# A trunk of dilated attention followed by a state-space layer

A Trainium2 kernel in Tile, and a series of changes to it. Each change is traced through the code, then its result is given.

The attention part runs 24 units, eight head pairs times three dilation groups, as a software pipeline in which iteration m projects unit m, scores unit m-1 and finishes unit m-2. Queries and keys come from seven block products per unit, in the order 0, 1, 5, 6, 4, 3, 2, whose weight blocks `difference` and `weights` form in place in two `wraw` tiles and `weights` splits into high and low parts in `w` tiles. Softmax pieces pass through `lg`, `pst`, `ph` and `pso` tiles into an `O` tile per group, and `merge` combines the three groups of a pair on Pool while later units run. Each call in the loop that issues work, except `merge_load`, goes through `step`, a `Program`, and `IN_ORDER` names PE, Activation, DVE and Pool as the engines that keep code order. Data and slot dependences between engines and DMAs become semaphore waits that the scheduler derives from tile accesses.

## The inputs

The reference program's inputs, by name, type and shape:

~~~text
x: float32 [1, 1024, 1024]
rel_bias: float32 [32, 16]
attn_pre_norm: float32 [1, 1024]
attn_w_in: float32 [1, 1024, 10240]
attn_w_out: float32 [1, 1024, 1024]
attn_post_norm: float32 [1, 1024]
ssm_pre_norm: float32 [1, 1024]
ssm_w_in: float32 [1, 1024, 2048]
ssm_a_re: float32 [1, 64, 64]
ssm_a_im: float32 [1, 64, 64]
ssm_log_dt: float32 [1, 64]
ssm_b_re: float32 [1, 64, 64, 16]
ssm_b_im: float32 [1, 64, 64, 16]
ssm_c_re: float32 [1, 64, 16, 64]
ssm_c_im: float32 [1, 64, 16, 64]
ssm_d: float32 [1, 1024]
ssm_w_glu: float32 [1, 1024, 1024]
ssm_b_glu: float32 [1, 1024]
ssm_w_out: float32 [1, 1024, 1024]
ssm_post_norm: float32 [1, 1024]
~~~

## The kernel

This version passes the check below. Parts that the changes do not touch are left out, as marked.

~~~python
import math
from contextlib import ExitStack
import numpy as np
import concourse.bass as bass
import concourse.tile as tile
from concourse import mybir
F32 = mybir.dt.float32
F32R = mybir.dt.float32r
I32 = mybir.dt.int32
AF = mybir.ActivationFunctionType
ALU = mybir.AluOpType
PSUM = bass.MemoryType.PSUM
DRAM = bass.MemoryType.DRAM
P = 128
S = 1024
D = 1024
KT = 8
H = 512
NEG = -1.0e30
EPS = 1e-6
AHEAD = 600
EARLY = 4
IDLE = 6
K_GATED = (4, 5, 6, 0, 1, 2, 3, 7)
K_ORDER = tuple(range(8))
ORD = (1, 4, 8)
DIL = (1, 4, 16)
def f32(ap):
    return ap.bitcast(F32)
HEADS = (slice(0, 64), slice(64, 128))
IN_ORDER = tuple(getattr(mybir.EngineType, x) for x in ("PE", "Activation", "DVE", "Pool"))
class Halves:
    def __init__(self, low, high):
        self.parts = low, high
    def __getitem__(self, at):
        p, k, cols = at
        if isinstance(k, slice):
            return self.parts[k.start // 4][p, :, cols]
        return self.parts[k // 4][p, k % 4, cols]
class Ctx:
    def slot(self, name, dt=F32, tag=None):
        self.turn ^= 1
        tag = tag or "ab"[self.turn]
        return self.ring.tile([P, H], dt, tag=tag, name=name, bufs={"a": 3, "b": 4}[tag])
def rstd(c, ss):
    nc = c.nc
    v = c.small.tile([P, 1], F32, tag="vv", name="vv")
    sh = c.small.tile([P, 1], I32, tag="rs_i", name="rs_i")
    y = c.small.tile([P, 1], F32, tag="rs_y", name="rs_y")
    t = c.small.tile([P, 1], F32, tag="rs_t", name="rs_t")
# ... lines 51 to 61 left out
def split(c, hi, lo, src, scale=None, engine=None):
# ... lines 63 to 66 left out
    else:
        nc.scalar.activation(hi, src, AF.Copy, scale=scale)
        nc.vector.scalar_tensor_tensor(lo, src, scale, f32(hi), op0=ALU.mult, op1=ALU.subtract)
def load_w(c, src):
    nc = c.nc
    with c.tc.high_priority(AHEAD):
        raw = c.wraw.tile([P, KT * P], F32, tag="wraw", name="wraw")
        nc.sync.dma_start(raw, src)
        hi, lo = (c.wsp.tile([P, KT * P], F32R, tag="w", name=n) for n in ("whi", "wlo"))
        c.last_lo = split(c, hi, lo, raw, engine=c.w_engine).ins
    return hi, lo
def proj_part(c, ps, w, h, ks, first=True):
# ... lines 79 to 82 left out
    for m, (k, n) in enumerate(order):
        nc.tensor.matmul(ps, w[n == 2][:, k * P:k * P + P], h[n == 1][:, k, :], start=first and k == 0 and m == 0,
                         stop=m == len(order) - 1 and k == KT - 1, skip_group_check=True)
def proj_half(c, w, h):
    pool, tag = ((c.psj, "psj"), (c.pst, "pst"))[c.banks % 2]
    c.banks += c.wide
    ps = pool.tile([P, H], F32, tag=tag, name="psj")
    proj_part(c, ps, w, h, range(KT))
    return ps
def transpose_half(c, xn):
    ps = c.pst.tile([P, H], F32, tag="pst", name="pst")
    for j in range(4):
        c.nc.tensor.transpose(ps[:, j * P:(j + 1) * P], xn[:, j * P:(j + 1) * P], c.ident)
    return ps.rearrange("p (k n) -> p k n", k=4)
class Behind:
    def __init__(self, c):
        self.c, self.last = c, None
    def __call__(self, make):
        if self.last is None:
            i = make()
        else:
            with self.c.tc.issue_after(self.last):
                i = make()
        self.last = i.ins
def square(c, i, x, sq):
    ss = c.squares[i] = c.small.tile([P, 1], F32, tag="ss", name="ss")
    return c.nc.scalar.activation(sq, x, AF.Square, accum_out=ss)
def first_row(c, x, x1, sq, grow, pgs, h, splits):
# ... lines 111 to 123 left out
    for b in range(2):
        ps = transpose_half(c, x[:, b * H:b * H + H])
        ks = slice(b * 4, b * 4 + 4)
        act(lambda: nc.scalar.copy(hh[:, ks, 0:P], ps))
        dve(lambda: nc.vector.tensor_tensor(hl[:, ks, 0:P], ps, f32(hh[:, ks, 0:P]), op=ALU.subtract))
        act(splits[1 + b][0])
        splits[1 + b][1]()
# ... lines 131 to 133 left out
def norm_transpose0(c, i, x, sq, grow, h, cols):
    nc = c.nc
    if i not in c.squares:
        square(c, i, x, sq)
    r = rstd(c, c.squares.pop(i))
# ... lines 139 to 145 left out
def norm_transpose1(c, x, gcol, h, cols):
    nc = c.nc
    ss = c.small.tile([P, 2], F32, tag="ss", name="ss")
# ... lines 149 to 160 left out
def bias_rows(c, a):
    nc = c.nc
    re = c.cst.tile([33, 16], F32, name="relx")
    nc.sync.dma_start(re[0:32, :], a["rel_bias"])
    nc.vector.memset(re[32:33, :], NEG)
    for g in range(3):
        oh, vec = c.slot("oneh"), c.slot("vec")
        nc.sync.dma_start(oh[0:33, 0:384], a["onehot"][:, g * 384:(g + 1) * 384])
        ps = c.pst.tile([P, H], F32, tag="pst", name="psb")
# ... lines 170 to 172 left out
def load_bias(c, p, g):
    t = c.attn.tile([P, 2, 256], F32, tag="T", name="T", bufs=1)
    at = 0 if g < 2 else P
    src = bass.AP(c.vec_dr.tensor, c.vec_dr.offset + (g * 16 + 2 * p) * 384 + at, [[1, P], [384, 2], [1, 256 - at]])
    c.nc.sync.dma_start(t[:, :, at:256], src)
    return t
def evac_q(c, ps, g, t0, q):
    n = ps.shape[1] // ORD[g]
    at = (S - t0) // ORD[g] - n
    hi, lo = (t.rearrange("p (r l) -> p r l", r=ORD[g])[:, :, at:at + n] for t in q)
    split(c, hi, lo, ps.rearrange("p (l r) -> p r l", r=ORD[g])[:, :, ::-1], 0.125)
def evac_k(c, ps, g, t0, k):
    n = ps.shape[1] // ORD[g]
    at = t0 // ORD[g]
    hi, lo = (t.rearrange("p (r l) -> p r l", r=ORD[g])[:, :, at:at + n] for t in k)
    split(c, hi, lo, ps.rearrange("p (l r) -> p r l", r=ORD[g]))
def first_values(c, a, rows):
    nc = c.nc
    wh, wl = ([c.vslot(2 * n + b, F32R) for b in range(2)] for n in range(2))
    def parts(n):
        hi, lo = (w[n // 2][:, n % 2 * 2:n % 2 * 2 + 2] for w in (wh, wl))
        engine = nc.gpsimd if n % 2 else nc.vector
        return (lambda: nc.scalar.copy(hi, c.raw_first[n]),
                lambda: engine.tensor_tensor(lo, c.raw_first[n], f32(hi), op=ALU.subtract))
    c.squares = {}
    c.behind = behind = rows(0, [parts(n) for n in range(4)])
    done = [behind]
    for i in range(8):
# ... lines 201 to 207 left out
        ps = ps_pool.tile([P, H], F32, tag=tag, name="psv")
# ... lines 209 to 219 left out
ACC = (0, 0, 2, 1, 2, 1, 1)
class Quads:
    def __init__(self, c):
        nc = c.nc
        self.c = c
        def part(th, kh):
            return [t.parts[kh] for t in c.h[th]]
        add, sub = ALU.add, ALU.subtract
        def tt(o, x, y, op):
            nc.vector.tensor_tensor(o, x, y, op=op)
        def parts(slots, t):
            hi, lo = (c.vslot(s, F32R) for s in slots)
            split(c, hi, lo, t)
            return hi, lo
# ... lines 234 to 251 left out
        t2, t3 = c.vslot(2, F32), c.vslot(3, F32)
        self.sums = [t2[:, 0:2], t2[:, 2:4], t3[:, 0:2]]
        self.tmp = t3[:, 2:4].rearrange("p a x -> p (a x)")
        c.forms = self.rows
# ... lines 256 to 258 left out
    def quad(self, raw, order, product, banks, use):
        c, nc = self.c, self.c.nc
        b11, b12, b21, b22 = raw
        n = b11.shape[2]
        tmp = self.tmp[:, 0:4 * n].rearrange("p (k x) -> p k x", k=4)
        def sub(o, x, y):
            nc.vector.tensor_tensor(o, x, y, op=ALU.subtract)
            return o
        def weights(i):
            with c.tc.high_priority(AHEAD):
                if i == 0:
                    x = b11
                elif i in (1, 2):
                    x = (b21, b22)[i - 1]
                elif i == 5:
                    sub(b11, b12, b11)
                    x = sub(tmp, b22, b11)
                elif i == 6:
                    x = sub(b12, b22, b12)
                elif i == 4:
                    x = b11
                else:
                    x = sub(b21, b21, tmp)
                hi, lo = (c.wsp.tile([P, KT * P], F32R, tag="w", name=t)[:, 0:4 * n].rearrange("p (k x) -> p k x", k=4)
                          for t in ("whi", "wlo"))
                split(c, hi, lo, x)
            return hi, lo
        accs = [None] * 3
        for i in order:
            w = weights(i)
            if accs[ACC[i]] is None:
                accs[ACC[i]] = banks(ACC[i])
            acc = accs[ACC[i]]
            product(i, self.rows[i], w, acc)
            self.done += 1
            for job in self.jobs.get(self.done, ()):
                job()
            with c.tc.high_priority(AHEAD):
                for b, ps in enumerate(acc):
                    p1, u2, u3 = (self.at(s, b) for s in self.sums)
                    if i == 0:
                        nc.scalar.copy(p1, ps)
# ... lines 301 to 312 left out
    def values(self, a, ch):
# ... lines 314 to 320 left out
        def banks(n):
            pool, tag = ((c.psj, "psj"), (c.psl, "psl"), (c.pso, "pso"))[n]
            return [pool.tile([P, 2, 256], F32, tag=tag, name="psq") for _ in range(2)]
        def product(i, r, w, acc):
            for t in range(4):
                o = acc[t // 2][:, t % 2]
                ts = slice(t * P, t * P + P)
                for k in range(4):
                    for n, (x, y) in enumerate(((0, 0), (0, 1), (1, 0))):
                        nc.tensor.matmul(o, r[x][:, k, ts], w[y][:, k, :], skip_group_check=True,
                                         start=i in (0, 4, 5) and t % 2 == k == n == 0, stop=k == 3 and n == 2)
        def use(th, nh, b, t):
            off = c.v_dr.offset + ((g * 2 + hf) * S + (4 * th + 2 * b) * P) * H + 256 * nh
            dst = bass.AP(c.v_dr.tensor, off, [[H, P], [P * H, 2], [1, 256]])
            nc.sync.dma_start(dst, t.rearrange("p (i x) -> p i x", i=2))
        self.at = lambda s, b: s[:, b]
        self.quad(quarters, [0, 1, 5, 6, 4, 3, 2], product, banks, use)
def gates(c, a, h, es):
    nc = c.nc
# ... lines 340 to 352 left out
def v_phase(c, a, rows):
# ... lines 354 to 359 left out
    scr = c.wraw.tile([P, D], F32, tag="wraw", name="scr")
# ... lines 361 to 369 left out
def ms_col(g, n, h, qt):
    return (n * 16 + h * 8 + 7 - qt, n * 16 + h * 8 + (qt ^ 1), n * 16 + h * 8 + qt)[g]
def out_tile(c, g, O):
    if not c.compact:
        c.compact = [c.outs.tile([64] + s, F32, name=f"cm{n}")
                     for n, s in enumerate(([3, 2, 32], [3, 32], [2, 32]))]
    if len(O) == g:
        O.append(c.outs.tile([P, S], F32, tag="O", name=f"O{g}", bufs=4))
    return O[g]
class Unit:
    def __init__(self, c, m):
        self.c = c
        self.p, self.g = divmod(m, 3)
        self.first = m == 0
        self.w = {}
        self.pt, self.ph, self.lg, self.po = {}, {}, {}, {}
    def load(self, w_in):
        c = self.c
        with c.tc.high_priority(AHEAD):
            raw = []
            for n in range(2):
                t = c.wraw.tile([P, KT * P], F32, tag="wraw", name="wraw")
                c.nc.sync.dma_start(t, w_in[(3 * n + self.g) * 8 + self.p])
                raw.append([t[:, x * H:x * H + H] for x in range(2)])
        (self.b11, self.b21), (self.b12, self.b22) = raw
    def difference(self):
        self.c.nc.vector.tensor_tensor(self.b12, self.b22, self.b12, op=ALU.subtract)
    def weights(self, i):
        c = self.c
        b11, b21, b12, b22 = self.b11, self.b21, self.b12, self.b22
        one, two = c.nc.vector, c.nc.vector if self.first else c.nc.gpsimd
        if i == 5:
            one.tensor_tensor(b11, b12, b11, op=ALU.add)
        src = {0: b11, 1: b21, 5: b11, 6: b12, 4: b11, 3: b21, 2: b22}[i]
        w = self.w[i] = c.wsp.tile([P, 2, H], F32R, tag="w", name="wqk")
        c.last_lo = split(c, w[:, 0], w[:, 1], src, engine=two).ins
        if i == 5:
            two.tensor_tensor(b21, b21, b11, op=ALU.subtract)
            two.tensor_tensor(b11, b22, b11, op=ALU.subtract)
    def product(self, i):
        c = self.c
        if i == 0:
            self.X = c.psx.tile([P, H], F32, tag="x", name="x")
        elif i in (1, 4):
            self.Y = c.psy.tile([P, H], F32, tag="y", name="y")
# ... lines 415 to 417 left out
        for m, (b, x, y) in enumerate(order):
            c.nc.tensor.matmul(ps, w[:, y, b * P:b * P + P], rows[x][:, b, :], start=i in (0, 1, 4) and m == 0,
                               stop=m == len(order) - 1, skip_group_check=True)
    def sums(self, i):
        c, nc, g = self.c, self.c.nc, self.g
        if i == 0:
# ... lines 424 to 438 left out
    def keys_of(self, ps):
        return ps.rearrange("p (l r) -> p r l", r=ORD[self.g])
    def queries_of(self, ps):
        return self.keys_of(ps)[:, :, ::-1]
    def qk(self, i):
        c, g = self.c, self.g
        if i == 1:
            self.q, self.k = ([c.attn.tile([P, S], F32R, tag=x + y, name=x + y, bufs=1) for y in "hl"] for x in "qk")
# ... lines 447 to 455 left out
    def load_v(self, n):
        c, p, g = self.c, self.p, self.g
        vp = self.vp = c.attn.tile([P, 4, P], F32, tag="vp", name="vp", bufs=1)
        o = ORD[g]
        off = c.v_dr.offset + (g * 2 + p // 4) * S * H + p % 4 * P
        parts = (((vp, 4 * n * P, P),), ((vp[:, 0::2], 2 * n, 1), (vp[:, 1::2], o * P + 2 * n, 1)), ((vp, 4 * n, 1),))[g]
        for dst, at, step in parts:
            src = bass.AP(c.v_dr.tensor, off + at * H, [[o * H, P], [step * H, dst.shape[1]], [1, P]])
            c.nc.sync.dma_start(dst, src)
        if n == 0:
            self.bt = load_bias(c, p, g)
    def split_v(self, n):
        c, vp = self.c, self.vp
        if n == 0:
            self.v = c.attn.tile([P, KT, 2, P], F32R, tag="vs", name="vs", bufs=1)
# ... lines 471 to 475 left out
    def logits(self, n):
# ... lines 477 to 484 left out
        if u == 0 and js[0] == 0:
            self.ms = c.small.tile([P, 32], F32, tag="ms", name="ms")
        (qh, ql), (kh, kl) = self.q, self.k
        psl = c.psa.tile([P, 2, H], F32, tag="psl", name="psl")
        piece = c.attn.tile([P, 4 * 256], F32, tag="lg", name="lg", bufs=4).rearrange("p (h j w) -> p h j w", h=2, j=len(js))
# ... lines 490 to 498 left out
        for j, o, qs, ks in parts:
            for i, (x, y) in enumerate(((qh, kl), (ql, kh), (qh, kh))):
                for h in range(2):
                    nc.tensor.matmul(psl[:, h, o], x[HEADS[h], qs], y[HEADS[h], ks],
                                            start=j == js[0] and i == 0, stop=i == 2, skip_group_check=True)
        for j, o, _, _ in parts:
            w = o.stop - o.start
# ... lines 506 to 510 left out
    def exps(self, u, x):
        c, g, ms = self.c, self.g, self.ms
        if x == 0:
            self.nm = c.small.tile([P, 2, 4], F32, tag="nm", name="nm")
# ... lines 515 to 522 left out
    def transposed(self, u, blocks):
        c = self.c
        pt = c.pst.tile([P, H], F32, tag="pst", name="pt")
        for n, (h, j, part) in enumerate(blocks):
            c.nc.tensor.transpose(pt[:, n * P:(n + 1) * P], self.lg[u, j][:, h, part * P:part * P + P], c.ident)
        return pt, P * len(blocks)
    def split_weights(self, u, x):
        c = self.c
        parts = []
        for pt, wd in self.pt.pop((u, x)):
            t = c.attn.tile([P, 2, H], F32R, tag="ph", name="ph", bufs=2)
# ... lines 534 to 545 left out
    def T(self, u, x):
        if self.g == 2:
            self.pt[u, x] = [self.transposed(u, [(h, 2 * x + n, 0) for n in range(2) for h in range(2)])]
        else:
            self.pt[u, x] = [self.transposed(u, [(x, j, part) for _, _, parts in bank for j, part in parts])
                             for bank in self.banks(u)]
    def PV(self, u, x):
        c, nc = self.c, self.c.nc
        weights, vs = self.ph.pop((u, x)), self.v
        if self.g == 2:
            hi, lo = weights[0]
            po = c.pso.tile([P, 2, 2, P], F32, tag="pso", name="pso")
            jobs = [(po[:, n].rearrange("p h q -> p (h q)"), vs[:, 4 * u + 2 * x + n, y], w[:, 256 * n:256 * n + 256])
                    for n in range(2) for y, w in ((0, hi), (0, lo), (1, hi))]
        else:
            po = c.pso.tile([P, H], F32, tag="pso", name="pso")
            jobs = []
            for bank, ws in zip(self.banks(u), weights):
                at = 0
                for kb, col, parts in bank:
# ... lines 566 to 571 left out
        self.po[u, x] = po
    def store(self, u, x):
        c, nc, g = self.c, self.c.nc, self.g
        po, out = self.po.pop((u, x)), out_tile(c, g, c.outputs[self.p])
        if g == 2:
            for h in range(2):
                dst = out[HEADS[h], (2 * u + x) * 256:(2 * u + x) * 256 + 256].rearrange("p (r n) -> p r n", r=2)
                (nc.scalar.copy, nc.vector.tensor_copy)[h](dst, po[HEADS[h], :, h, ::-1])
            return
        rows = HEADS[x]
        if g == 0:
            dst = out[rows].rearrange("p (i n) -> p i n", i=8)[:, :, 64 - 64 * u:128 - 64 * u]
            fr = [po[y, ::-1].rearrange("p (n i) -> p i n", i=8) for y in HEADS]
        else:
            dst = out[rows].rearrange("p (b r n) -> p r b n", b=2, r=4)[:, 2 * u:2 * u + 2]
            fr = [po[y].rearrange("p (r l) -> p r l", r=2)[:, :, ::-1].rearrange("p r (n b) -> p r b n", b=2) for y in HEADS]
        nc.scalar.copy(dst, fr[0])
        nc.vector.tensor_tensor(dst, dst, fr[1], op=ALU.add)
def put_ms(c, g, ms):
    nc = c.nc
    pt = c.pst.tile([P, H], F32, tag="pst", name="ptm")
    nc.tensor.transpose(pt[0:32, 0:P], ms, c.ident)
    mt = c.small.tile([32, P], F32, tag="mt", name="mt", bufs=1)
# ... lines 595 to 608 left out
def merge_load(c, p):
    cm, e, d = c.compact
    src = bass.AP(c.ms_dr.tensor, c.ms_dr.offset + p * 3 * 4096, [[32, 64], [2048, 6], [1, 32]])
    c.nc.sync.dma_start(cm.rearrange("p g m n -> p (g m) n"), src)
def merge_maxima(c):
    nc = c.nc
    cm, e, d = c.compact
# ... lines 616 to 618 left out
    nc.vector.tensor_tensor(mx, mx, m[:, 2], op=ALU.max)
    nc.vector.tensor_tensor(e, m, mx.unsqueeze(1).to_broadcast([64, 3, 32]), op=ALU.subtract)
    nc.scalar.activation(e, e, AF.Exp)
def merge_weights(c, p):
    nc = c.nc
    cm, e, d = c.compact
# ... lines 625 to 632 left out
def weights_of(c, p, g):
    if g:
        w = c.wraw.tile([P, S], F32, tag="wraw", name="mw")
    else:
        w = c.outs.tile([P, S], F32, tag="O", name="mw", bufs=4)
# ... lines 638 to 642 left out
    def __init__(self, c):
        self.c, self.last = c, {}
# ... lines 645 to 654 left out
def attn_units(c, w_in):
    nc, tc = c.nc, c.tc
    units = [Unit(c, m) for m in range(24)]
    c.outputs = [[] for _ in range(8)]
    step = Program(c)
    units[0].load(w_in)
    for i in (0, 1, 5):
        if i == 5:
            units[0].difference()
        units[0].weights(i)
    for m in range(26):
        cur = units[m] if m < 24 else None
        one = units[m - 1] if 1 <= m < 25 else None
        two = units[m - 2] if m >= 2 else None
        nxt = units[m + 1] if m + 1 < 24 else None
        def run(*steps):
            for unit, name, *args in steps:
                if unit is not None:
                    step(getattr(unit, name), *args)
        if one and one.g == 0:
            extra = rotations(c, one.p)
        elif two and c.merge is not None:
            extra = merge(c, c.merge, c.outputs[c.merge], two.g)
            if two.g == 1:
                c.merge = None
        else:
            extra = iter(())
        def more(n):
            for _ in range(n):
                step(next, extra, None)
        weigh = c.merge if two and two.g == 0 else None
        if weigh is not None:
            step(merge_maxima, c)
        run((cur, "product", 0), (cur, "sums", 0), (two, "PV", 0, 1), (two, "T", 1, 0),
            (two, "split_weights", 1, 0), (two, "exps", 1, 1), (two, "store", 0, 1), (cur, "weights", 6), (cur, "weights", 4))
        if weigh is not None:
            step(merge_weights, c, weigh)
        else:
            more(1)
        run((cur, "product", 1), (cur, "sums", 1), (one, "logits", 0),
            (two, "PV", 1, 0), (two, "T", 1, 1), (two, "split_weights", 1, 1), (two, "store", 1, 0), (cur, "weights", 3))
        more(2)
        run((cur, "product", 5), (cur, "sums", 5), (one, "logits", 1), (two, "PV", 1, 1))
        if two:
            c.pair = two.p
            step(put_ms, c, two.g, two.ms)
        run((one, "split_v", 0), (one, "load_v", 1), (two, "store", 1, 1), (one, "exps", 0, 0), (cur, "weights", 2),
            (nxt, "load", w_in))
        more(5)
        run((cur, "product", 6), (cur, "sums", 6), (one, "logits", 2), (one, "exps", 0, 1), (cur, "product", 4),
            (cur, "sums", 4), (one, "T", 0, 0), (one, "split_weights", 0, 0), (one, "split_v", 1), (cur, "load_v", 0),
            (one, "logits", 3), (nxt, "difference"), (nxt, "weights", 0), (cur, "qk", 1), (cur, "qk", 4), (cur, "product", 3), (cur, "qk", 3),
            (nxt, "weights", 1), (one, "PV", 0, 0), (one, "T", 0, 1), (one, "split_weights", 0, 1),
            (one, "store", 0, 0), (one, "exps", 1, 0), (cur, "product", 2), (cur, "sums", 2), (cur, "qk", 2), (nxt, "weights", 5))
        more(9)
        if two and two.g == 2:
            merge_load(c, two.p)
            if two.p < 7:
                c.merge = two.p
            else:
                c.last = c.outputs[7]
def merge(c, p, O, part):
    nc = c.nc
    halves = [slice(n * H, n * H + H) for n in range(2)]
    for g in ((2, 0), (1,))[part]:
        for n, cols in enumerate(halves):
            w = c.slot("mw", tag="b")
            off = c.wt_dr.offset + (p * 3 + g) * 2048 + n * H
            for h in range(2):
                nc.sync.dma_start(w[HEADS[h]], bass.AP(c.wt_dr.tensor, off + h * S, [[0, 64], [1, H]]))
            nc.gpsimd.tensor_tensor(O[g][:, cols], O[g][:, cols], w, op=ALU.mult)
            yield
    for cols in halves:
        nc.gpsimd.tensor_tensor(O[2][:, cols], O[2][:, cols], O[part][:, cols], op=ALU.add)
        yield
    if part == 0:
        return
    if p >= EARLY:
        for cols in halves:
            w = c.slot("mg", tag="b")
            nc.sync.dma_start(w, c.g_dr[p, :, cols])
            nc.gpsimd.tensor_tensor(O[2][:, cols], O[2][:, cols], w, op=ALU.mult)
            yield
    nc.sync.dma_start(c.on_dr[p], O[2])
def merge_last(c, O, w):
# ... lines 740 to 744 left out
    g7 = c.wraw.tile([P, S], F32, tag="wraw", name="mg")
# ... lines 746 to 748 left out
def row_tile(pool, th, kh, part):
    return pool.tile([P, 4, H], F32R, tag=f"a{th}{kh}{part}", name=f"h{part}{th}{kh}")
def attention(c, a):
    nc, tc = c.nc, c.tc
    c.h = h = []
    c.w_engine = nc.vector
    c.merge = c.compact = None
    with tc.tile_pool(name="vphase", bufs=1, side="right", reuse_waits="tile") as pool:
        for th in range(2):
            h.append([Halves(*(row_tile(pool if th > kh else c.pa, th, kh, x) for kh in range(2))) for x in "hl"])
        c.vslot = lambda n, dt: (pool if n in (2, 3, 10, 11) else c.pf).tile([P, 4, H], dt, tag=f"v{n}", name=f"v{n}")
        tabs = pool.tile([P, 11, 2, 32], F32, tag="tabs", name="tabs")
        pairs = [(tabs[:, k, 0, :], tabs[:, k, 1, :]) for k in range(11)]
        c.apow, c.bfac, c.rot = pairs[0:3], pairs[3], pairs[4:11]
        c.vextra = pool.tile([P, 256], F32, tag="extra", name="extra")
# ... lines 764 to 767 left out
        def load_x(i):
            c.last_x = nc.sync.dma_start(xs[i], a["x"][i * P:(i + 1) * P, :]).ins
# ... lines 770 to 773 left out
        zeros, idle = c.slot("zeros", F32R, tag="a"), c.psl.tile([P, H], F32, tag="psl", name="idle")
        nc.vector.memset(f32(zeros), 0.0)
        def wait(n):
            for _ in range(n):
                nc.tensor.matmul(idle, zeros[:, 0:P], zeros, start=True, stop=True)
# ... lines 779 to 789 left out
        pgs = [c.pst.tile([P, H], F32, tag="pst", name="pg") for _ in range(2)]
# ... lines 791 to 803 left out
    c.attn = c.es_attn.enter_context(tc.tile_pool(name="attn", bufs=1, side="right", reuse_waits="tile"))
    attn_units(c, a["w_in"])
    return h
def in_order(c, srcs, h, use, after=None, start=None, ws=()):
    t = 0
    def one(e, th, ps):
        nonlocal t
        use(e, th, ps)
        if after:
            after(t)
        t += 1
    ws = list(ws) or [load_w(c, srcs[e]) for e in range(2 if start else 0)]
    if start == "block":
        jobs = [(e, th) + ((c.psj, "psj"), (c.psl, "psl"))[th] for th in range(2) for e in range(2)]
        pss = [pool.tile([P, H], F32, tag=tag, name="psb") for _, _, pool, tag in jobs]
        for ks in (range(KT - 2), range(KT - 2, KT)):
            for ps, (e, th, _, _) in zip(pss, jobs):
                proj_part(c, ps, ws[e], h[th], ks)
                if ks[0]:
                    one(e, th, ps)
    elif start == "half":
        for e in range(2):
            one(e, 0, proj_half(c, ws[e], h[0]))
        pss = [c.psj.tile([P, H], F32, tag="psj", name="psj") for _ in range(2)]
        for part in range(2):
            cs = slice(part * 256, part * 256 + 256)
            for e in range(2):
                proj_part(c, pss[e][:, cs], ws[e], [x[:, :, cs] for x in h[1]], range(KT), part == 0)
                if part:
                    one(e, 1, pss[e])
    c.wide = int(start == "half")
    pairs = 2 if start == "half" else 0
    for e in range(len(ws), len(srcs) - pairs):
        w = load_w(c, srcs[e])
        for th in range(2):
            one(e, th, proj_half(c, w, h[th]))
    ws = []
    for e in range(len(srcs) - pairs, len(srcs)):
        ws.append((e, load_w(c, srcs[e])))
    for th in range(2):
        for e, w in ws:
            one(e, th, proj_half(c, w, h[th]))
    c.banks = c.wide = 0
def silu2(c, t, ps):
    nc = c.nc
    with c.tc.high_priority(AHEAD):
        return (nc.scalar.activation(t, ps, AF.Tanh, scale=0.5).ins,
                nc.vector.scalar_tensor_tensor(t, t, 1.0, ps, op0=ALU.add, op1=ALU.mult).ins)
def attn_gate(c, a, h):
# ... lines 853 to 857 left out
    g = [(c.pb.tile([P, KT, H], F32R, tag=f"b{i}", name=f"gh{i}"),
          c.pb.tile([P, KT, H], F32R, tag=f"b{2 + i}", name=f"gl{i}")) for i in range(2)]
    raw = [c.pb.tile([P, KT, H], F32, tag=f"b{4 + i}", name=f"wo{i}") for i in range(2)]
    def load_out(p, n):
        nc.sync.dma_start(raw[n][:, p, :], a["w_out"][p, :, n * H:n * H + H])
# ... lines 863 to 871 left out
    def use(p, th, ps):
# ... lines 873 to 879 left out
        for i in range(2):
            dh, dl = (x[:, p, :].rearrange("p (i n) -> p i n", i=4)[:, :, 64 * th:64 * th + 64] for x in g[i])
            split(c, dh, dl, f[:, 4 * i:4 * i + 4, :])
    weights = []
    def step(t):
        if t < 7 - EARLY:
            early(EARLY + t)
        if t == 1:
            with c.tc.issue_after(c.last_hi), c.tc.issue_after(c.early_lo):
                merge_maxima(c)
                merge_weights(c, 7)
        c.wide = int(t >= 3)
        if t == 2 * EARLY - 2:
            with c.tc.high_priority(AHEAD):
                weights.extend(weights_of(c, 7, g) for g in range(3))
    ws = {}
    for t, (p, th) in enumerate(((0, 0), (0, 1), (1, 0), (1, 1), (2, 0), (3, 0), (2, 1), (3, 1))):
        if th == 0:
            ws[p] = load_w(c, a["w_in"][48 + p])
        use(p, th, proj_half(c, ws[p], h[th]))
        step(t)
    c.wide = c.banks = 0
    merged = merge_last(c, c.last, weights)
    early(7)
    c.gates_done = c.silu
# ... lines 905 to 907 left out
def out_part(c, ps, g, w, i, n, ks, cols=slice(0, H)):
# ... lines 909 to 913 left out
    for m, (n, k, x, y) in enumerate(todo):
        nc.tensor.matmul(ps, x[:, k, ts], y[:, k, cols], start=n == m == 0, stop=n == KT - 1 and m == len(todo) - 1)
def out_bank(c, i):
    pool, tag = ((c.psj, "psj"), (c.pso, "pso"), (c.psl, "psl"))[i % 3]
    return pool.tile([P, H], F32, tag=tag, name="pso")
def out_half(c, g, w, i, n, ks):
    ps = out_bank(c, i)
    out_part(c, ps, g, w, i, n, ks)
    return ps
def out_norm(c, pss, post, x):
    nc = c.nc
    ss = c.small.tile([P, 2], F32, tag="ss2", name="ss2")
# ... lines 926 to 934 left out
def out_norm_last(c, parts, post, x, done):
    nc = c.nc
    ss = c.small.tile([P, 4], F32, tag="ss3", name="ss3")
# ... lines 938 to 951 left out
def out_tiles(c, g, w, post, res, done, order, late, last=None):
# ... lines 953 to 957 left out
    for i in range(8):
# ... lines 959 to 962 left out
        elif i < 7:
            for n in range(2 if i < 6 or not last else 1):
                pss[i + 1][n] = out_half(c, g, w, i + 1, n, ks)
        x = c.wraw.tile([P, D], F32, tag="wraw", name="xr")
        c.nc.sync.dma_start(x, res(i))
        if i == 7 and last:
            parts = [(pss[i][0], slice(0, H))]
            for n in range(2):
                cols = slice(n * 256, n * 256 + 256)
                ps = c.psl.tile([P, H], F32, tag="psl", name="pso")[:, 0:256]
# ... lines 973 to 978 left out
def post_weight(c, src):
    t = c.outs.tile([P, D], F32, tag="O", name="post", bufs=4)
    c.nc.sync.dma_start(t, bass.AP(src.tensor, src.offset, [[0, P], [1, D]]))
    return t
def attn_out(c, a, g, raw):
# ... lines 984 to 995 left out
    gcol = c.cst.tile([P, KT], F32, name="gcol")
# ... lines 997 to 1000 left out
    def done(i, x):
        if i in (5, 6):
            ws.append(load_w(c, a["ssm_w_in"][len(ws)]))
        if i % 4 == 0:
            th = i // 4
            h1[th] = (c.pb.tile([P, KT, H], F32R, tag=("b4", "b0")[th], name=f"h1h{th}"),
                      c.pb.tile([P, KT, H], F32R, tag=("b5", "b2")[th], name=f"h1l{th}"))
# ... lines 1008 to 1011 left out
class Vec:
    def __init__(self, c, scr):
        self.nc, self.scr, self.at = c.nc, scr, 0
        self.v = c.nc.vector
    def new(self, n):
        t = self.scr[:, self.at:self.at + n]
        self.at += n
        return t
    def tt(self, out, a, b, op):
        self.v.tensor_tensor(out, a, b, op=op)
    def ts(self, out, a, s1, op0, s2=None, op1=None):
        if s2 is None:
            self.v.tensor_scalar(out, a, s1, None, op0=op0)
        else:
            self.v.tensor_scalar(out, a, s1, s2, op0=op0, op1=op1)
    def stt(self, out, a, s, b, op0, op1):
        self.v.scalar_tensor_tensor(out, a, s, b, op0=op0, op1=op1)
    def nearest(self, out, a, s):
        self.ts(out, a, s, ALU.mult)
        self.ts(out, out, 12582912.0, ALU.add)
        self.ts(out, out, 12582912.0, ALU.subtract)
    def exp(self, out, x, n):
        A, M = ALU.add, ALU.mult
# ... lines 1035 to 1048 left out
        self.nearest(t, k, 0.5)
        self.tt(k, k, t, ALU.subtract)
        for kk in (t, k):
            self.ts(r.bitcast(I32), kk, 127.0, A, 8388608.0, M)
            self.tt(out, out, r, M)
        self.at = at
    def sincos(self, sn, cs, x, n):
        A, M = ALU.add, ALU.mult
# ... lines 1057 to 1095 left out
    def cmul(self, outr, outi, xr, xi, wr, wi, n):
        t = self.scr[:, self.at:self.at + n]
        self.tt(outr, xr, wr, ALU.mult)
        self.tt(t, xi, wi, ALU.mult)
        self.tt(outr, outr, t, ALU.subtract)
        self.tt(outi, xr, wi, ALU.mult)
        self.tt(t, xi, wr, ALU.mult)
        self.tt(outi, outi, t, ALU.add)
def ssm_scalars(c, a, scr):
    nc = c.nc
    v = Vec(c, scr)
    M = ALU.mult
# ... lines 1108 to 1124 left out
    lr, li = lam[:, 0:32], lam[:, 32:64]
    v.ts(nr, ar, 1.0, ALU.subtract)
    v.tt(rd, lr, lr, M)
    v.tt(t, li, li, M)
# ... lines 1129 to 1135 left out
    v.tt(t, nr, li, M)
    v.tt(fi, fi, t, ALU.subtract)
    v.tt(fi, fi, rd, M)
    nc.vector.tensor_copy(c.rot[0][0], cs[:, 32:64])
# ... lines 1140 to 1148 left out
class Prep:
    def __init__(self, c, a, v):
        nc = c.nc
        self.c, self.a = c, a
        O = []
        o = [out_tile(c, c_, O) for c_ in range(4)]
        def table(t, at, w):
            r, i = (t[:, at + n * 32 * w:at + (n + 1) * 32 * w].rearrange("p (k x) -> p k x", k=32) for n in range(2))
            nc.vector.memset(r[:, :, 0:1], 1.0)
            nc.vector.memset(i[:, :, 0:1], 0.0)
            return r, i
        def cmul(out, x, w):
# ... lines 1161 to 1164 left out
            v.tt(t, x[1], wi, ALU.mult)
            v.tt(out[0], out[0], t, ALU.subtract)
            v.tt(out[1], x[0], wi, ALU.mult)
            v.tt(t, x[1], wr, ALU.mult)
            v.tt(out[1], out[1], t, ALU.add)
        def cut(t, a, b):
            return [y[:, :, a:b] for y in t]
# ... lines 1172 to 1200 left out
    def powers(self, et):
# ... lines 1202 to 1204 left out
        ca = outers(c, [c.wraw.tile([P, D], F32, tag="wraw", name=f"ca{n}") for n in range(2)], self.tmp,
# ... lines 1206 to 1215 left out
    def products(self, et):
# ... lines 1217 to 1219 left out
        pk = c.pst.tile([P, H], F32, tag="pst", name="pk")
# ... lines 1221 to 1230 left out
        for b in range(2):
            BT = c.slot("BT", tag="b").rearrange("p (g r s) -> p r g s", g=4, r=2)
            for k in range(2):
                pt = c.pst.tile([P, H], F32, tag="pst", name="ptb")
# ... lines 1235 to 1238 left out
def outers(c, out, tmp, w, x, neg=False, engine=None):
# ... lines 1240 to 1246 left out
    v.tensor_tensor(t, xi, wi, op=ALU.mult)
    v.tensor_tensor(o, o, t, op=ALU.subtract)
    v.tensor_tensor(i, xr, wi, op=ALU.mult)
    v.tensor_tensor(t, xi, wr, op=ALU.mult)
    if neg:
        v.scalar_tensor_tensor(i, i, -1.0, t, op0=ALU.mult, op1=ALU.subtract)
    else:
        v.tensor_tensor(i, i, t, op=ALU.add)
    return [y[:, 0:4 * j * n].rearrange("p (k x) -> p k x", k=4) for y in out]
def rotations(c, et):
    nc = c.nc
    v = nc.gpsimd
    t = c.attn.tile([P, 192], F32, tag="rotc", name="rotc", bufs=1)
    for at, off, w in ((0, 0, 16), (128, S, 8)):
        src = bass.AP(c.tab_dr.tensor, c.tab_dr.offset + off + et * 4 * w, [[S + H, P], [32 * w, 2], [1, 4 * w]])
        nc.sync.dma_start(t[:, at:at + 8 * w].rearrange("p (n x) -> p n x", n=2), src)
    rot2 = [[t[:, at + n * 4 * w:at + (n + 1) * 4 * w].rearrange("p (k x) -> p k x", k=4) for n in range(2)]
            for at, w in ((0, 16), (128, 8))]
    shape = [P, 4, 8, 16]
    xr, xi = (y.unsqueeze(2).to_broadcast(shape) for y in rot2[0])
    wr, wi = (y.unsqueeze(3).to_broadcast(shape) for y in rot2[1])
    def store(n, t):
        for s in range(2):
            dst = bass.AP(c.rot_dr.tensor, c.rot_dr.offset + (et * 3 + n) * 64 * S + s * P, [[S, 64], [256, 4], [1, P]])
            nc.sync.dma_start(dst, t[HEADS[s]].rearrange("p (k x) -> p k x", k=4))
    for part in range(2):
        out, tmp = c.slot("rt", tag="b"), c.slot("rtmp", tag="b")
        o, t = (x.rearrange("p (k j x) -> p k j x", k=4, j=8) for x in (out, tmp))
        v.tensor_tensor(o, xr, wi if part else wr, op=ALU.mult)
        yield
        v.tensor_tensor(t, xi, wr if part else wi, op=ALU.mult)
        yield
        v.tensor_tensor(o, o, t, op=ALU.add if part else ALU.subtract)
        store(part, out)
        yield
    yield
    yield
    nc.scalar.activation(tmp, out, AF.Copy, scale=-1.0)
    store(2, tmp)
def bview(ap, n):
    return ap.unsqueeze(2).to_broadcast([ap.shape[0], ap.shape[1], n])
class Ssm:
    def __init__(self, c, a, et):
        self.c, self.a, self.et = c, a, et
def ssm_loads(self):
    c, et = self.c, self.et
    nc = c.nc
    def tl(name, w=128):
        return c.ssm.tile([P, 8, w], F32, name=name, tag=name, bufs=2)
# ... lines 1296 to 1303 left out
def ssm_taps(self):
    c, et = self.c, self.et
    if et % 4 == 0:
        c.taps.append(c.pb.tile([P, 4, 8, P], F32, tag=("b1", "b3")[et // 4], name="taps"))
    t = self.M = c.taps[et // 4][:, et % 4]
    self.CA = c.ssm.tile([P, 8, 144], F32, name="CA", tag="CA", bufs=2)
# ... lines 1310 to 1314 left out
def ssm_input(self):
    c = self.c
    self.U = c.ssm.tile([P, 8, P], F32, name="U", tag="U", bufs=3)
    self.load_U = c.nc.sync.dma_start(self.U, c.u_dr[self.et].rearrange("p (g n) -> p g n", g=8))
def ssm_states1(self):
    ssm_states(self, 1)
def ssm_states(self, half=0):
    c, et, BT, Cg, Sg = self.c, self.et, self.BT, self.Cg, self.Sg
    nc = c.nc
    U = self.U
    lo, hi = slice(0, 64), slice(64, 128)
    if et < 7 or half == 0:
        X2 = c.outs.tile([P, D], F32, tag="O", name="X", bufs=4).rearrange("p (b g n) -> p b g n", b=2, g=4)
        self.X = [X2[:, b] for b in range(2)]
    for b in (half,) if et == 7 else range(2):
        gs = slice(b * 4, b * 4 + 4)
        T1, T2 = (c.ssm.tile([P, 4, P], F32, name=n, tag=n, bufs=2) for n in ("T1", "T2"))
        X = self.X[b]
        pv = c.psl.tile([P, 4, P], F32, tag="psl", name="pv")
# ... lines 1334 to 1346 left out
        nc.vector.tensor_tensor(T2[hi], Sg[hi, gs], T1[lo], op=ALU.mult)
        c.last_X = nc.vector.tensor_tensor(X[:, :, 1:P], X[:, :, 1:P], T2[:, :, 0:P - 1], op=ALU.subtract).ins
def ssm_outputs(self):
    c, et, U, M, CA = self.c, self.et, self.U, self.M, self.CA
    nc = c.nc
    for b in range(2):
        X = self.X[b]
        T1, T2 = (c.ssm.tile([P, 4, P], F32, name=n, tag=n, bufs=2) for n in ("Y1", "Y2"))
        py = c.pso.tile([P, 4, P], F32, tag="pso", name="py")
# ... lines 1356 to 1366 left out
def y_view(c, et, th):
    return bass.AP(c.y_dr.tensor, c.y_dr.offset + et * P * S + th * 4 * 16384, [[P, P], [16384, 4], [1, P]])
LAST_HALF = 27
def layer1(c, a, h1, ws):
    nc, tc = c.nc, c.tc
    c.ssm = c.es_pa.enter_context(tc.tile_pool(name="ssm", bufs=1, side="left", reuse_waits="tile"))
    def use_u(et, th, ps):
        ut = c.slot("ut")
        with tc.high_priority(AHEAD):
            nc.scalar.copy(ut.rearrange("p (i n) -> p i n", i=4)[:, ::-1, :], ps.rearrange("p (i n) -> p i n", i=4))
            dst = bass.AP(c.u_dr.tensor, c.u_dr.offset + et * P * S + (1 - th) * 4 * 16384, [[P, P], [16384, 4], [1, P]])
            nc.sync.dma_start(dst, ut.rearrange("p (i n) -> p i n", i=4))
    def use_z(et, th, ps):
        z = c.slot("z1")
        with tc.high_priority(AHEAD):
            nc.scalar.activation(z, ps, AF.Tanh, scale=0.5)
            nc.vector.scalar_tensor_tensor(z, z, 1.0, ps, op0=ALU.add, op1=ALU.mult)
            nc.sync.dma_start(c.z_dr[et, :, th * H:th * H + H], z)
# ... lines 1385 to 1392 left out
    at[LAST_HALF + 1].append((ssm_states1, 7))
    def run(t):
        for stage, e in at[t + 1]:
            if stage is ssm_loads and e == 1:
                with tc.issue_after(groups[0].load_U.ins):
                    stage(groups[e])
            else:
                stage(groups[e])
    def use(e, th, ps):
        (use_u if e < 8 else use_z)(e % 8, th, ps)
    run(-1)
    in_order(c, [a["ssm_w_in"][e] for e in range(16)], h1, use, run, start="half", ws=ws)
    for t in range(32, 39):
        run(t)
    return groups[7].load_U.ins
def glu(c, a, last_input):
    nc, tc = c.nc, c.tc
    bh = c.cst.tile([P, KT], F32, name="bh")
# ... lines 1411 to 1413 left out
    ring = [x[:, n * H:n * H + H] for x in (c.outs.tile([P, D], F32, tag="O", name="gy", bufs=4) for _ in range(3)) for n in range(2)]
    ws, behind = [], [c.last_X]
    for th, tags in enumerate((("b1", "b4"), ("b5", "b3"))):
        g.append([c.pb.tile([P, KT, H], F32R, tag=t, name=f"g{th}{t}") for t in tags])
# ... lines 1418 to 1430 left out
    y2.append([c.pb.tile([P, KT, H], F32R, tag=t, name=f"y0{t}") for t in ("b0", "b2")])
    def use(eo, th, ps):
        if th == 1 and len(y2) == 1:
            y2.append([c.pa2.tile([P, KT, H], F32R, tag=t, name=f"y1{t}") for t in ("y1h", "y1l")])
# ... lines 1435 to 1444 left out
def trunk(tc, a):
# ... lines 1446 to 1451 left out
    with ExitStack() as es:
        pool = lambda name, **k: es.enter_context(tc.tile_pool(name=name, **k))
# ... lines 1454 to 1462 left out
        c.ps = lambda name, bufs: c.es_ps.enter_context(tc.tile_pool(name=name, bufs=bufs, space=PSUM, reuse_waits="tile"))
        c.psl, c.psj = c.ps("psl", 2), c.ps("psj", 2)
        c.dr = pool("dr", bufs=1, space=DRAM)
        dram = lambda name, shape: c.dr.tile(shape, F32, name=name)
# ... lines 1467 to 1482 left out
        c.identr = c.cst.tile([P, P], F32R, name="identr")
        c.ident = f32(c.identr)
        c.rho = c.cst.tile([P, 64], F32, name="rho")
        c.dsk = c.cst.tile([P, 8], F32, name="dsk")
        c.es_pa = es.enter_context(ExitStack())
        c.pa = c.es_pa.enter_context(tc.tile_pool(name="pa", bufs=1, side="left"))
        es_pf = es.enter_context(ExitStack())
        c.pf = es_pf.enter_context(tc.tile_pool(name="pf", bufs=1, side="left", reuse_waits="tile"))
# ... lines 1491 to 1495 left out
        c.pa3 = c.es_pa.enter_context(tc.tile_pool(name="pa3", bufs=1, side="left", reuse_waits="tile"))
        c.psl, c.psj = c.ps("psl2", 2), c.ps("psj2", 2)
        c.pb = es.enter_context(tc.tile_pool(name="pb", bufs=1, side="right", reuse_waits="tile"))
        c.low_last = True
        g, raw = attn_gate(c, a, h)
        z112 = c.outs.tile([P, D], F32, tag="O", name="z112", bufs=4)[:, 0:8 * 112]
# ... lines 1502 to 1508 left out
        c.pa2 = c.es_pa.enter_context(tc.tile_pool(name="pa2", bufs=1, side="left", reuse_waits="tile"))
        y2 = glu(c, a, last_input)
        w = [[c.pa2.tile([P, KT, H], F32R, tag=f"w0{x}", name=f"wf0{x}") for x in "hl"],
             [c.pb.tile([P, KT, H], F32R, tag=t, name=f"wf1{t}") for t in ("b1", "b4")]]
        for n in range(2):
            for k in range(KT):
                rw = c.wraw.tile([P, H], F32, tag="wraw", name="wfr")
# ... lines 1516 to 1521 left out
def t5_buckets(dist):
    n = np.maximum(dist, 1).astype(np.float32)
    large = 16 + (np.log(n / np.float32(16)) / np.float32(math.log(128.0)) * np.float32(16)).astype(np.int32)
    return np.where(dist < 16, dist, np.minimum(large, 31))
def shape_constants():
    oh = np.zeros((33, 3, 384), np.float32)
    for g in range(3):
        for x in range(384):
# ... lines 1530 to 1532 left out
            if g == 2:
                ok = ok and d % 2 == 0
            oh[int(t5_buckets(np.asarray(dist))) if ok else 32, g, x] = 1.0
    return {"onehot": oh.reshape(33, 3 * 384), "ident": np.eye(128, dtype=np.float32)}
def pack_w(w):
    k, n = w.shape
    return np.ascontiguousarray(w.reshape(k // 128, 128, n // 128, 128).transpose(2, 1, 0, 3).reshape(n // 128, 128, -1))
# ... lines 1540 to 1542 left out
    def col(x):
        return cg(x.reshape(8, 128).T)
    def gp(x):
        return cg(x.reshape(32, 2, 64).transpose(1, 2, 0).reshape(128, 32))
    def gpc(x):
        return cg(x.reshape(32, 2, 64, 16).transpose(1, 2, 0, 3).reshape(128, 32, 16))
# ... lines 1549 to 1575 left out
def kernel(**inputs):
# ... lines 1577 to 1580 left out
    for name, arr in layout1(inputs).items():
        feed[f"in_{name}_dram"] = arr
        args[name] = nc.dram_tensor(
            f"in_{name}_dram", arr.shape, mybir.dt.from_np(arr.dtype), kind="ExternalInput").ap()
    args["out"] = nc.dram_tensor("out_0_dram", (S, D), F32, kind="ExternalOutput").ap()
# ... lines 1586 to 1590 left out
~~~

## The check

Each version is built for the chip and then run in the instruction-level simulator with its race detector on. The run must end, and the outputs must be finite and agree with the reference within bounds. A version can fail by a data race (a PSUM bank conflict among them), a semaphore race, a deadlock, NaN or inf, wrong values, a read of memory that it has not written, or a refusal by the build. The simulator fills memory that was never written with NaN and refuses most reads of bytes that still belong to an earlier tile. Tile gives a tile its slot at its first write; tiles of one tag take their slots in the order in which the code first writes them, while other ready work may be reordered; a deadlock over slots is found when the kernel is built.

## Change 1, to the kernel above

~~~diff
--- before.py
+++ after.py
@@ -392,13 +392,12 @@
                 c.nc.sync.dma_start(t, w_in[(3 * n + self.g) * 8 + self.p])
                 raw.append([t[:, x * H:x * H + H] for x in range(2)])
         (self.b11, self.b21), (self.b12, self.b22) = raw
-    def difference(self):
-        self.c.nc.vector.tensor_tensor(self.b12, self.b22, self.b12, op=ALU.subtract)
     def weights(self, i):
         c = self.c
         b11, b21, b12, b22 = self.b11, self.b21, self.b12, self.b22
         one, two = c.nc.vector, c.nc.vector if self.first else c.nc.gpsimd
         if i == 5:
+            one.tensor_tensor(b12, b22, b12, op=ALU.subtract)
             one.tensor_tensor(b11, b12, b11, op=ALU.add)
         src = {0: b11, 1: b21, 5: b11, 6: b12, 4: b11, 3: b21, 2: b22}[i]
         w = self.w[i] = c.wsp.tile([P, 2, H], F32R, tag="w", name="wqk")
@@ -659,8 +658,6 @@
     step = Program(c)
     units[0].load(w_in)
     for i in (0, 1, 5):
-        if i == 5:
-            units[0].difference()
         units[0].weights(i)
     for m in range(26):
         cur = units[m] if m < 24 else None
@@ -703,9 +700,9 @@
         more(5)
         run((cur, "product", 6), (cur, "sums", 6), (one, "logits", 2), (one, "exps", 0, 1), (cur, "product", 4),
             (cur, "sums", 4), (one, "T", 0, 0), (one, "split_weights", 0, 0), (one, "split_v", 1), (cur, "load_v", 0),
-            (one, "logits", 3), (nxt, "difference"), (nxt, "weights", 0), (cur, "qk", 1), (cur, "qk", 4), (cur, "product", 3), (cur, "qk", 3),
-            (nxt, "weights", 1), (one, "PV", 0, 0), (one, "T", 0, 1), (one, "split_weights", 0, 1),
-            (one, "store", 0, 0), (one, "exps", 1, 0), (cur, "product", 2), (cur, "sums", 2), (cur, "qk", 2), (nxt, "weights", 5))
+            (one, "logits", 3), (nxt, "weights", 0), (cur, "qk", 1), (cur, "qk", 4), (cur, "product", 3), (cur, "qk", 3),
+            (nxt, "weights", 1), (one, "PV", 0, 0), (one, "T", 0, 1), (one, "store", 0, 0),
+            (one, "exps", 1, 0), (nxt, "weights", 5), (one, "split_weights", 0, 1), (cur, "product", 2), (cur, "sums", 2), (cur, "qk", 2))
         more(9)
         if two and two.g == 2:
             merge_load(c, two.p)
~~~

The change drops `difference`, does its subtraction inside `weights(5)`, and reorders the end of the unit loop so that the next unit's `weights(5)` moves ahead of `product(2)` and `split_weights(0, 1)` of `one` comes between them. Two things are to be checked: whether `b12` holds the difference before `weights(5)` and `weights(6)` use it, and whether the `w` slot for `weights(5)` can free without waiting in a cycle on `product(2)`.

In `weights`, index 0 takes `b11`, 1 takes `b21`, 2 takes `b22`, and `b12` is read for 5 and 6. The startup loop runs 0, 1, 5. The main loop issues 0, 1, 5 for `nxt` and 6 for that unit in the following iteration. The new subtraction is the first DVE instruction of `weights(5)`, the add that reads `b12` is the next, and `weights(6)` comes later. Each of the 24 units subtracts once, and both readers get `b22` minus the loaded `b12`.

When `weights(5)` is issued, products 0, 1, 5, 6, 4 and 3 of `cur` are already ahead on PE, so the live `w` tiles are those of 2 and of the next 0 and 1. A slot of index 3 is freed by a product already issued. For a slot of index 2, `product(2)` has its weights, and its bank exists, since `product` makes `X` or `Y` only for 0, 1 and 4. PE reaches it behind `PV(0, 0)` and `T(0, 1)`, which use nothing issued after `split_v(1)`. The moved `split_weights(0, 1)` feeds only `PV(0, 1)` in the next iteration, so no wait points back.

Verdict: it passes the check.

Result: the version passed the check.

## Change 2, on top of change 1

~~~diff
--- before.py
+++ after.py
@@ -671,6 +671,8 @@
         if one and one.g == 0:
             extra = rotations(c, one.p)
         elif two and c.merge is not None:
+            if two.g == 0:
+                step(merge_weights, c, c.merge)
             extra = merge(c, c.merge, c.outputs[c.merge], two.g)
             if two.g == 1:
                 c.merge = None
@@ -679,15 +681,10 @@
         def more(n):
             for _ in range(n):
                 step(next, extra, None)
-        weigh = c.merge if two and two.g == 0 else None
-        if weigh is not None:
-            step(merge_maxima, c)
-        run((cur, "product", 0), (cur, "sums", 0), (two, "PV", 0, 1), (two, "T", 1, 0),
-            (two, "split_weights", 1, 0), (two, "exps", 1, 1), (two, "store", 0, 1), (cur, "weights", 6), (cur, "weights", 4))
-        if weigh is not None:
-            step(merge_weights, c, weigh)
-        else:
-            more(1)
+        run((cur, "product", 0), (two, "split_weights", 0, 1), (cur, "sums", 0), (cur, "weights", 6),
+            (two, "exps", 1, 1), (two, "PV", 0, 1), (two, "T", 1, 0), (two, "split_weights", 1, 0), (two, "store", 0, 1),
+            (cur, "weights", 4))
+        more(0 if two and two.g == 0 else 1)
         run((cur, "product", 1), (cur, "sums", 1), (one, "logits", 0),
             (two, "PV", 1, 0), (two, "T", 1, 1), (two, "split_weights", 1, 1), (two, "store", 1, 0), (cur, "weights", 3))
         more(2)
@@ -702,11 +699,12 @@
             (cur, "sums", 4), (one, "T", 0, 0), (one, "split_weights", 0, 0), (one, "split_v", 1), (cur, "load_v", 0),
             (one, "logits", 3), (nxt, "weights", 0), (cur, "qk", 1), (cur, "qk", 4), (cur, "product", 3), (cur, "qk", 3),
             (nxt, "weights", 1), (one, "PV", 0, 0), (one, "T", 0, 1), (one, "store", 0, 0),
-            (one, "exps", 1, 0), (nxt, "weights", 5), (one, "split_weights", 0, 1), (cur, "product", 2), (cur, "sums", 2), (cur, "qk", 2))
+            (one, "exps", 1, 0), (nxt, "weights", 5), (cur, "product", 2), (cur, "sums", 2), (cur, "qk", 2))
         more(9)
         if two and two.g == 2:
             merge_load(c, two.p)
             if two.p < 7:
+                step(merge_maxima, c)
                 c.merge = two.p
             else:
                 c.last = c.outputs[7]
@@ -1276,8 +1274,6 @@
         v.tensor_tensor(o, o, t, op=ALU.add if part else ALU.subtract)
         store(part, out)
         yield
-    yield
-    yield
     nc.scalar.activation(tmp, out, AF.Copy, scale=-1.0)
     store(2, tmp)
 def bview(ap, n):
~~~

The change moves `merge_maxima` and `merge_weights` to unit boundaries, carries `split_weights(0, 1)` into the next iteration, and drops two yields from `rotations`. Two things are to be checked: whether `merge_weights` fills `wt_dr` from the right pair's `compact` before `merge` reads it, and whether the `pst` banks written by `T(0, 1)` are read by `split_weights(0, 1)` before a later `pst` tile needs them.

When `two.g == 2`, `put_ms` runs before `merge_load(c, two.p)`, which fills `cm` with all three groups of that pair. `merge_maxima` follows at once, then `c.merge = two.p`. In the next iteration `one.g` is 1 and `two.g` is 0, so the branch calls `merge_weights(c, c.merge)` before the generator exists, and its first step comes in `more(2)`. The next `merge_load` comes three iterations after the last one, so pair and order are right. That iteration has `more(0)`, leaving 2 + 5 = 7 steps ahead of `store(0, 0)`; six finish reading the old `O[0]`.

`T(0, 1)` of `one` writes its `pst` tiles late in iteration m. The next `transposed` call is `T(1, 0)`, which stands in iteration m+1 behind `split_weights(0, 1)`, now run on the same unit as `two`. That split needs `ph` slots freed by `PV(0, 0)` or earlier, ahead of `T(0, 1)` on PE, and `PV(0, 1)` follows it. PE therefore waits only for a split whose own inputs PE has already produced. Units are `two` for m from 2 to 25, so all 24 are split.

Verdict: it passes the check.

Result: the version passed the check.

## Change 3, on top of change 1

~~~diff
--- before.py
+++ after.py
@@ -679,17 +679,18 @@
         def more(n):
             for _ in range(n):
                 step(next, extra, None)
+        run((cur, "product", 0), (cur, "sums", 0), (cur, "weights", 6),
+            (two, "exps", 1, 1), (two, "PV", 0, 1), (two, "T", 1, 0), (two, "split_weights", 1, 0), (two, "store", 0, 1),
+            (cur, "weights", 4))
         weigh = c.merge if two and two.g == 0 else None
         if weigh is not None:
             step(merge_maxima, c)
-        run((cur, "product", 0), (cur, "sums", 0), (two, "PV", 0, 1), (two, "T", 1, 0),
-            (two, "split_weights", 1, 0), (two, "exps", 1, 1), (two, "store", 0, 1), (cur, "weights", 6), (cur, "weights", 4))
-        if weigh is not None:
-            step(merge_weights, c, weigh)
         else:
             more(1)
         run((cur, "product", 1), (cur, "sums", 1), (one, "logits", 0),
             (two, "PV", 1, 0), (two, "T", 1, 1), (two, "split_weights", 1, 1), (two, "store", 1, 0), (cur, "weights", 3))
+        if weigh is not None:
+            step(merge_weights, c, weigh)
         more(2)
         run((cur, "product", 5), (cur, "sums", 5), (one, "logits", 1), (two, "PV", 1, 1))
         if two:
~~~

The change moves `weights(6)` and `exps(1, 1)` forward in the first `run`, places `merge_maxima` after that `run`, and places `merge_weights` after `weights(3)`. Two things are to be checked: whether `merge_weights` writes `wt_dr` before the first `merge` step reads it, and whether `exps(1, 1)` leaves intact the `lg` blocks that `T(1, 0)` then reads.

In iterations with `two.g == 0` and a pending pair, `weigh` is set, `merge_maxima` runs and the `else` with `more(1)` is skipped. `merge` is a generator, so creating `extra` issues nothing; its first DMA from `c.wt_dr` is issued by `more(2)`. The new `merge_weights(c, weigh)` stands between `weights(3)` and that `more(2)`. `merge_maxima` comes before it and leaves `e` as the exponentials. `cm` was loaded at the end of the previous iteration, and `merge_load` runs only where `two.g == 2`, so nothing reloads `compact` in between. Write and read reach `wt_dr` in code order.

`exps` makes `self.nm` at `x == 0`, so `exps(1, 1)` uses the tile of `exps(1, 0)`, issued in the previous iteration, when all four `logits` calls were issued too. `T(u, 0)` reads `self.lg[u, j]`, and the loop already places `exps(0, 0)` and `exps(0, 1)` ahead of `T(0, 0)`. The methods take `u` as an index, so the blocks that both calls leave are the input `T(1, 0)` is written for. `weights(6)` needs only `b12`, set in `weights(5)`, and a slot, and one is free by the time `product(0)` has run.

Verdict: it passes the check.

Result: the version passed the check.

## Change 4, to the kernel above

~~~diff
--- before.py
+++ after.py
@@ -1279,8 +1279,6 @@
         v.tensor_tensor(o, o, t, op=ALU.add if part else ALU.subtract)
         store(part, out)
         yield
-    yield
-    yield
     nc.scalar.activation(tmp, out, AF.Copy, scale=-1.0)
     store(2, tmp)
 def bview(ap, n):
~~~

The change deletes the two bare yields in `rotations`, so the negating activation and `store(2, tmp)` are issued two steps earlier. Two things are to be checked: whether the Pool operations on `out` and `tmp` finish before the activation reads `out` and overwrites `tmp`, and whether Activation's wait for Pool at its new place closes no cycle with the in-order steps around it.

In the last pass, `part` 1, Pool multiplies into `o`, multiplies into `t`, adds `t` to `o`, and `store(1, out)` is issued, each group ended by a yield. The two passes use six steps, and the seventh now issues the activation. `o` and `t` are views of `out` and `tmp`. The activation reads `out`, which the Pool add wrote, and overwrites `tmp`, which that add read. Both are tile dependences, so Activation waits for the add whatever the number of yields. `store(1, out)` only reads `out`, and `store(2, tmp)` reads what the activation wrote.

The iteration offers `more(1)`, `more(2)` and `more(5)`, so step seven is the fourth of `more(5)`; it was the first of `more(9)`. Ahead of the add, Pool holds the earlier `rotations` operations and the work of `weights` 6, 4, 3 and 2, all issued before step seven. The two passes take four tiles of tag `b`, which has four slots, so no slot is wanted from this iteration. Nothing ahead of the add on Pool needs an Activation instruction behind the new place, and the wait closes no cycle.

Verdict: it passes the check.

Result: the version passed the check.

## Change 5, to the kernel above

~~~diff
--- before.py
+++ after.py
@@ -685,8 +685,9 @@
         weigh = c.merge if two and two.g == 0 else None
         if weigh is not None:
             step(merge_maxima, c)
-        run((cur, "product", 0), (cur, "sums", 0), (two, "PV", 0, 1), (two, "T", 1, 0),
-            (two, "split_weights", 1, 0), (two, "exps", 1, 1), (two, "store", 0, 1), (cur, "weights", 6), (cur, "weights", 4))
+        run((cur, "product", 0), (cur, "sums", 0), (cur, "weights", 6),
+            (two, "exps", 1, 1), (two, "PV", 0, 1), (two, "T", 1, 0), (two, "split_weights", 1, 0), (two, "store", 0, 1),
+            (cur, "weights", 4))
         if weigh is not None:
             step(merge_weights, c, weigh)
         else:
~~~

The change reorders the first `run` of each iteration so that `weights(6)` and `exps(1, 1)` come before `PV(0, 1)` and `T(1, 0)`. Two things are to be checked: whether the `w` slot for `weights(6)` is free once `product(0)` has run, and whether `exps(1, 1)` finds its `lg` and `nm` inputs ready and leaves what `T(1, 0)` reads correct.

The `w` tiles are requested in the order 0, 1, 5, 6. When `weights(6)` is issued, those of 1 and 5 are still needed, and `product(0)`, the last reader of tile 0, is the first step of the iteration on PE. That product's weights were split before the iteration began. The slot therefore depends on nothing behind `weights(6)`. Its source `b12` was set by `difference` before `weights(5)`, also earlier.

All four `logits` calls of this unit were issued in the previous iteration, and `exps` makes `self.nm` only at `x == 0`, in `exps(1, 0)` at that iteration's end. `exps(1, 1)` thus finds both inputs. `T(u, 0)` reads `self.lg[u, j]`, and the loop runs `exps(0, 0)` and `exps(0, 1)` ahead of `T(0, 0)`, so with `u` as an index the state after both calls is what `T` reads. On PE the order stays `product(0)`, `PV(0, 1)`, `T(1, 0)`. `split_weights(1, 0)` follows `T(1, 0)` and takes `ph` slots freed by `PV(0, 1)` or earlier, so no engine waits for a later step.

Verdict: it passes the check.

Result: the version passed the check.

## Change 6, to the kernel above

~~~diff
--- before.py
+++ after.py
@@ -659,8 +659,6 @@
     step = Program(c)
     units[0].load(w_in)
     for i in (0, 1, 5):
-        if i == 5:
-            units[0].difference()
         units[0].weights(i)
     for m in range(26):
         cur = units[m] if m < 24 else None
@@ -693,6 +691,8 @@
             more(1)
         run((cur, "product", 1), (cur, "sums", 1), (one, "logits", 0),
             (two, "PV", 1, 0), (two, "T", 1, 1), (two, "split_weights", 1, 1), (two, "store", 1, 0), (cur, "weights", 3))
+        if weigh is not None:
+            step(merge_weights, c, weigh)
         more(2)
         run((cur, "product", 5), (cur, "sums", 5), (one, "logits", 1), (two, "PV", 1, 1))
         if two:
~~~

The change removes the startup call `units[0].difference()` and adds a call of `merge_weights` after `weights(3)`, keeping the earlier one. Two things are to be checked: whether `b12` of `units[0]` holds `b22` minus the loaded `b12` when `weights(5)` and `weights(6)` read it, and whether a second `merge_weights` on the same `compact` tiles leaves the correct weights in `wt_dr`.

`(nxt, "difference")` in the loop starts with `units[1]`, since `nxt` is `units[m + 1]`. The removed call was the one for `units[0]`, and `weights(5)` itself contains no subtraction into `b12`. For that unit `b12` still holds the loaded block B12 when `one.tensor_tensor(b11, b12, b11, op=ALU.add)` runs, giving B12 + B11 where B22 - B12 + B11 belongs. The two lines after the split make `b21` B21 - B12 - B11 and `b11` B22 - B12 - B11, the latter in place of B12 - B11. `weights(6)` splits B12 in place of B22 - B12.

Products 5, 6, 4 and 3 of `units[0]` use these blocks in iteration 0, so the queries and keys of pair 0, group 0 that take these products are wrong, and its attention output with them.

At the second place, both `merge_weights` calls stand ahead of `more(2)`, so they precede the first read by `merge`. They first run in iteration 5, after the wrong projections exist. Whatever weights they leave, the group 0 part of pair 0 is wrong before it is merged, and the output has wrong values.

Verdict: it gives wrong values.

Result: the version gave wrong values.

~~~text
output 0 (1, 1024, 1024): relative error 3.679e-01 (under 2e-2 is asked for); farthest at (0, 644, 1022): -1.0695312023162842 for 3.7496418952941895
~~~

## Change 7, on top of change 2

~~~diff
--- before.py
+++ after.py
@@ -694,7 +694,7 @@
             step(put_ms, c, two.g, two.ms)
         run((one, "split_v", 0), (one, "load_v", 1), (two, "store", 1, 1), (one, "exps", 0, 0), (cur, "weights", 2),
             (nxt, "load", w_in))
-        more(5)
+        more(3)
         run((cur, "product", 6), (cur, "sums", 6), (one, "logits", 2), (one, "exps", 0, 1), (cur, "product", 4),
             (cur, "sums", 4), (one, "T", 0, 0), (one, "split_weights", 0, 0), (one, "split_v", 1), (cur, "load_v", 0),
             (one, "logits", 3), (nxt, "weights", 0), (cur, "qk", 1), (cur, "qk", 4), (cur, "product", 3), (cur, "qk", 3),
@@ -1274,6 +1274,8 @@
         v.tensor_tensor(o, o, t, op=ALU.add if part else ALU.subtract)
         store(part, out)
         yield
+    yield
+    yield
     nc.scalar.activation(tmp, out, AF.Copy, scale=-1.0)
     store(2, tmp)
 def bview(ap, n):
~~~

The change restores the two bare yields in `rotations` and lowers `more(5)` to `more(3)`, which moves later steps of `extra` into `more(9)`. Two things are to be checked: whether `rotations` still reaches `store(2, tmp)` within its iteration, and whether the last `merge` step reading an old `O` tile can run before the `store(0, 0)` that needs its slot, without a cycle between Pool and Activation.

With the two yields back, `rotations` needs nine steps. Its iteration offers 1 + 2 + 3 + 9 = 15, so the third step of `more(9)` issues `store(2, tmp)`. The first place holds.

`merge` part 0 uses six steps, two multiplies each for `O[2]` and `O[0]`, then two adds; the sixth is the last reader of the old `O[0]`. With `two.g == 0` only `more(0)`, `more(2)` and `more(3)`, five steps, precede `store(0, 0)` of `one`, a group 1 unit that requests a new `O`. The four slots hold the old `O[0]`, `O[1]`, `O[2]` and the new `O[0]`.

Activation's `nc.scalar.copy(dst, fr[0])` waits for a slot, hence for the sixth step on Pool. Pool has `weights(5)` ahead of `more(9)`, whose `two.tensor_tensor(b21, b21, b11, op=ALU.subtract)` needs DVE's add into `b11`. DVE has the store's add ahead of that, and it reads `dst` from Activation's copy. The Trainium skill's PSUM page calls these three queues strict FIFO, and `IN_ORDER` keeps their order. The circle is closed and the build finds a deadlock.

Verdict: it deadlocks.

Result: the version deadlocked.

~~~text
DeadlockException: Deadlock detected!
Tile rotc_7093 (needed by I-7094, InstDMACopy from kernel.py::1257) is waiting for a slot of tag 'rotc' (without tag= or offset=, a tile's tag is its name) of pool 'attn' (bufs=1); all of that tag's slots are held by rotc_6010.
Tile wraw_5808 (needed by I-5809, InstDMACopy from kernel.py::392) is waiting for a slot of tag 'wraw' (without tag= or offset=, a tile's tag is its name) of pool 'wraw' (bufs=2); all of that tag's slots are held by wraw_5441, wraw_5443.
Tile vp_5795 (needed by I-5796, InstDMACopy from kernel.py::463) is waiting for a slot of tag 'vp' (without tag= or offset=, a tile's tag is its name) of pool 'attn' (bufs=1); all of that tag's slots are held by vp_5520.
[cut]
~~~
